# A change to a kernel

A Trainium2 kernel in raw Bass. Each change is traced through the code before it is run; then its result is given, and at the end why.

## The inputs

From the reference program:

~~~python
D_MODEL = 1024
BATCH = 1
SEQ = 512
DEPTH = 2
HEAD_DIM = 64
NSA_HEADS = 8
NSA_KV_GROUPS = 2
NSA_HPG = NSA_HEADS // NSA_KV_GROUPS
NSA_WIDTH = NSA_HEADS * HEAD_DIM
KV_WIDTH = NSA_KV_GROUPS * HEAD_DIM
CMP_BLOCK = 32
CMP_STRIDE = 16
CMP_HIDDEN = 128
SEL_BLOCK = 64
SEL_TOPK = 16
WINDOW = 512
Q_BLOCK = 128
GM_GROUPS = 8
GM_CHUNK = 128
GM_WIDTH = GM_GROUPS * HEAD_DIM
N_BRANCH = 2
D_FF = 2816
ROPE_THETA = 10000.0
EPS = 1e-6
NEG = -1e30
FORCE = 1e4
IN_SIZES = [NSA_WIDTH, 6 * KV_WIDTH, 3 * NSA_HEADS, 2 * GM_WIDTH, D_MODEL, D_MODEL]
IN_WIDTH = sum(IN_SIZES)
IN_SPLITS = np.cumsum(IN_SIZES)[:-1].tolist()
GRID_W = 64
CTX_LEN = 256
N_MIXERS = 2
N_POOL_GROUPS = 4
POOL_WINDOWS = (2, 4, 8, 16)
POOL_GROUP_DIM = D_MODEL // N_POOL_GROUPS
HEAD_DIM_2 = 128
N_Q_HEADS = D_MODEL // HEAD_DIM_2
N_KV_HEADS = 2
Q_PER_KV = N_Q_HEADS // N_KV_HEADS
QKV_DIM = (N_Q_HEADS + 2 * N_KV_HEADS) * HEAD_DIM_2
D_FF_2 = 4 * D_MODEL
N_MOD = 6
N_POOL_LAYERS = (DEPTH + 1) // 2
def setup_inputs(seed=0):
    out = dict(first_inputs(seed))
    for name, value in second_inputs(seed + 1).items():
        if name != "x":
            out[name + "_2"] = value
    return out
def setup_inputs(seed=0):
    import zlib
    import numpy as np
    out = dict(_drawn_inputs(seed))
    spreads = {}
    factors = {'cmp_pe': 7.724,
     'gm_ln_g': 4.613,
     'gm_ln_b': 4.607,
     'gm_bs': 3.21,
     'b_ada_2': 2.676,
     'g_mix_pre_2': 3.464,
     'g_mix_post_2': 2.702,
     'g_mlp_post_2': 2.881,
     'g_q_2': 8.0,
     'g_k_2': 8.0}
    for name, (base, spread) in spreads.items():
        noise = np.random.default_rng([zlib.crc32(name.encode()), seed]).standard_normal(out[name].shape)
        drawn = base * np.exp(spread * noise) if base else spread * noise
        out[name] = __import__('jax').numpy.asarray(drawn.astype(out[name].dtype))
    for name, factor in factors.items():
        out[name] = (out[name] * factor).astype(out[name].dtype)
    return out
~~~

## The kernel

This version passes the check below. Parts that the changes do not touch are left out, as marked.

~~~python
from contextlib import ExitStack
import numpy as np
import concourse.bass as bass
from concourse import mybir
F32 = mybir.dt.float32
F32R = mybir.dt.float32r
BF16 = mybir.dt.bfloat16
ALU = mybir.AluOpType
ACT = mybir.ActivationFunctionType
AX = mybir.AxisListType.X
D = 1024
KT = 8
# ... lines 13 to 30 left out
def plan():
# ... lines 32 to 34 left out
            out.append((a, idx, r0, nk, c, min(w, c0 + n - c)))
    def ffn1(l, j):
        cs = ffn_chunks(NF)
        for i, (f0, nf) in enumerate(cs):
            for p in range(0, nf, 2):
                out.append(("ffn_w_in", (l, j), 0, KT, (f0 + p) * 128, 256))
                out.append(("ffn_w_in", (l, j), 0, KT, (NF + f0 + p) * 128, 256))
            for g0, ng in ([cs[i - 1]] if i else []) + ([(f0, nf)] if i == len(cs) - 1 else []):
                cols("ffn_w_out", (l, j), g0 * 128, ng, 0, D, 2048 // ng)
    def ffn2(l):
        cs = ffn_chunks(NF2)
        for i, (f0, nf) in enumerate(cs):
            cols("w_mlp_in_2", (l,), 0, KT, f0 * 128, nf * 128, 256)
            for g0, ng in ([cs[i - 1]] if i else []) + ([(f0, nf)] if i == len(cs) - 1 else []):
                cols("w_mlp_out_2", (l,), g0 * 128, ng, 0, D, 2048 // ng)
    for l in range(2):
        ffn1(l, 0)
        cols("mix_w_in", (l,), 0, KT, 512, 512, 256)
        cols("mix_w_in", (l,), 0, KT, 1024, 256, 256)
        cols("mix_w_in", (l,), 0, KT, 0, 512, 256)
        out.append(("mix_w_in", (l,), 0, KT, 1280, 128))
        cols("mix_w_in", (l,), 0, KT, 1304, 1024, 256)
        for m in range(4):
            out.append(("mix_w_in", (l,), 0, KT, 2328 + 256 * m, 256))
            out.append(("proj_a", (l,), 0, 4, 256 * m, 256))
            out.append(("mix_w_in", (l,), 0, KT, 3352 + 256 * m, 256))
            out.append(("proj_b", (l,), 0, 4, 256 * m, 256))
        cols("w_out", (l,), 0, KT, 0, D, 256)
        ffn_start = len(out)
        ffn1(l, 1)
    def among(start, places):
        for g in (3, 2, 1, 0):
            out.insert(start + places[g], ("w_pool_2", (0,), 256 * g, 2, 0, 256))
    among(ffn_start, POOL_CONTEXT)
    SHARED[0] = ffn_start = len(out)
    ffn2(0)
    among(ffn_start, POOL_LATENTS)
    SHARED[1] = len(out)
    ffn2(0)
    cols("w_qkv_2", (0,), 0, KT, 1024, 512, 256)
    cols("w_qkv_2", (0,), 0, KT, 1024, 256, 256)
    cols("w_qkv_2", (0,), 0, KT, 0, 1024, 256)
    cols("w_qkv_2", (0,), 0, KT, 1280, 256, 256)
    cols("w_o_2", (0,), 0, KT, 0, D, 256)
# ... lines 79 to 84 stand in the diff
    out += [(2, 1, m, True, m < 2) for m in range(6)]
    return out
def vec_layout():
    at, out = 0, {}
    for name, n in (("norm_g", 48), ("ada_b", 144), ("final_g", 8), ("b_ada_2", 96), ("g_mix_pre_2", 16),
                    ("g_mix_post_2", 16), ("g_mlp_pre_2", 16), ("g_mlp_post_2", 16), ("pool_scale_2", 8),
                    ("g_q_2", 1), ("g_k_2", 1)):
        out[name] = at
        at += n
    return out, at
class Sem:
    def __init__(self, handle):
        self.handle, self.n, self.at, self.fresh = handle, 0, {}, set()
    def up(self, *event, by=1):
        assert event not in self.fresh, event
        self.fresh.add(event)
        self.n += by
        self.at[event] = self.n
        return self.handle, by
    def landed(self, *event):
        return self.up(*event, by=16)
    def again(self, *event):
        self.fresh.add(event)
        self.at[event] = self.n
    def to(self, *event):
        if COUNTING[0]:
            return self.handle, self.at.get(event, 1)
        return self.handle, self.at[event]
COUNTING = [True]
class Lane:
    def __init__(self, q):
        self.q, self.seen = q, {}
    def wait_ge(self, handle, value):
        if value > self.seen.get(id(handle), 0):
            self.seen[id(handle)] = value
            self.q.wait_ge(handle, value)
class Tally:
    def then_inc(self, *_):
        return self
    def op(self, *_, **__):
        return self
    wait_ge = matmul = transpose = activation = tensor_tensor = tensor_scalar = scalar_tensor_tensor = op
    tensor_copy = tensor_reduce = reciprocal = memset = bn_stats = bn_aggr = dma_start = op
class Space:
# ... lines 129 to 143 left out
def memory(nc, ctx):
# ... lines 145 to 149 left out
    M = Space()
    M.h = sb(ctx, "h", [128, KT, S])
    sb(ctx, "pad", [128, 8], side="right")
    lat, con, key = Space(), Space(), Space()
    M.lat, M.con, M.key = lat, con, key
# ... lines 155 to 157 left out
    M.raw = [sb(ctx, f"raw{i}", [128, 2048]) for i in range(NR)]
    M.WH = [sb(ctx, f"WH{i}", [128, 2048], F32R) for i in range(NW)]
    M.WL = [sb(ctx, f"WL{i}", [128, 2048], F32R) for i in range(NW)]
    M.araw = [sb(ctx, f"araw{i}", [128, 1024]) for i in range(NA)]
    M.cB = [sb(ctx, f"cB{i}", [128, 1024]) for i in range(2)]
    M.vec = sb(ctx, "vec", [128, (nv + 15) // 16 * 16])
    M.mods = sb(ctx, "mods", [128, 38 * 8])
    M.der = sb(ctx, "der", [128, 192])
    M.ident = sb(ctx, "ident", [128, 128])
    M.ones = sb(ctx, "ones", [128, 128])
    M.epsc = sb(ctx, "epsc", [128, 16])
    lat.scr = [sb(ctx, f"scr{i}", [128, S]) for i in range(4)]
    M.dummy = sb(ctx, "dummy", [128, 16])
    M.negm = sb(ctx, "negm", [128, 128], BF16)
    M.idb = sb(ctx, "idb", [128, 128], BF16)
    M.cneg = sb(ctx, "cneg", [128, 128], BF16)
    M.rowok = sb(ctx, "rowok", [128, 8])
    M.half = sb(ctx, "half", [128, 8])
    M.ctab = sb(ctx, "ctab", [128, 2, 32])
    M.edge = sb(ctx, "edge", [128, 4, 16])
    M.msk = sb(ctx, "msk", [128, 128])
    lat.rs = sb(ctx, "rs", [128, 16])
    M.banks = [ctx.enter_context(nc.psum_tensor(f"ps{i}", [128, 512], F32)) for i in range(8)]
    with ExitStack() as early:
        M.rows = [sb(early, f"row{j}", [128, 1024], side="right") for j in range(NE)]
    with ExitStack() as ph:
        M.hH = sb(ph, "hH", [128, 2, 4, S], F32R, side="right")
        M.hL = sb(ph, "hL", [128, 2, 4, S], F32R, side="right")
    with ExitStack() as ph:
        M.yaH = sb(ph, "yaH", [128, 4, S], F32R)
        M.yaL = sb(ph, "yaL", [128, 4, S], F32R)
# ... lines 189 to 209 left out
        M.ybH = sb(ph, "ybH", [128, 4, S], F32R)
        M.ybL = sb(ph, "ybL", [128, 4, S], F32R)
# ... lines 212 to 218 left out
        M.mH = sb(ph, "mH", [128, 8, S], F32R)
        M.mL = sb(ph, "mL", [128, 8, S], F32R)
    M.xc = sb(ctx, "xc", [128, KT, C])
    with ExitStack() as bc:
# ... lines 223 to 229 left out
        M.hHc = sb(bc, "hHc", [128, 2, 4, C], F32R)
        M.hLc = sb(bc, "hLc", [128, 2, 4, C], F32R)
        M.mac = sb(bc, "mac", [128, KT, C])
        with ExitStack() as sc:
# ... lines 234 to 236 left out
            M.sp = [sb(sc, f"s{i}", [128, S + 16], side="right") for i in range(2)]
# ... lines 238 to 240 left out
        M.ma = sb(ph, "ma", [128, KT, S])
# ... lines 242 to 245 left out
        M.KTt = sb(kv, "KTt", [128, 2, T], side="right")
        M.Vtk = sb(kv, "Vtk", [128, 6, 256], side="right")
# ... lines 248 to 257 left out
        M.Q = sb(ph, "Q", [128, 8, S])
# ... lines 259 to 265 left out
        M.Pb = [sb(ph, f"Pb{i}", [128, T]) for i in range(3)]
        M.PTb = sb(ph, "PTb", [128, 3, 3, S])
        M.st2 = sb(ph, "st2", [128, 4, 8])
# ... lines 269 to 272 left out
def build(nc, A, out):
    ctx = ExitStack()
    slots, adas = plan(), ada_plan()
    VEC, NV = vec_layout()
    with ctx:
        M = memory(nc, ctx)
# ... lines 279 to 284 left out
        ld_cB = [sem(f"ld_cB{i}") for i in range(2)]
# ... lines 286 to 298 left out
        v_one, v_wlo, v_row, v_mod, v_gain = sem("v_one"), sem("v_wlo"), sem("v_row"), sem("v_mod"), sem("v_gain")
# ... lines 300 to 328 left out
        def set_aside(*group):
            now.order.remove(bank_of[group])
        def put_back(*group):
            now.order.append(bank_of[group])
# ... lines 333 to 340 left out
        for b_, l_, m_, a1, a2 in adas:
# ... lines 342 to 356 left out
            return slots[k][3] * slots[k][5]
        def shared(k):
            return k % 2 == 1 and SHARED[0] + NW <= k < SHARED[1] + NW
        def wlo(k):
            return p_wlo.to(k) if shared(k) else v_wlo.to(k)
        def view(t, k):
            return t[k % NW][:, 0:size(k)].rearrange("p (k c) -> p k c", k=slots[k][3])
        def slot_pe(pe, want):
            k = now.pe
            assert slots[k][0] == want, (slots[k], want)
            now.pe += 1
            pe.wait_ge(*a_whi.to(k))
            pe.wait_ge(*wlo(k))
            return k
        def split_act(act, upto):
            for k in range(now.split["act"], min(upto, len(slots))):
                n = size(k)
                act.wait_ge(*ld_raw[k % NR].to(k))
                if k >= NW:
                    act.wait_ge(*mm.to("slot", k - NW))
                act.q.activation(M.WH[k % NW][:, 0:n], M.raw[k % NR][:, 0:n], ACT.Copy).then_inc(*a_whi.up(k))
                now.split["act"] = k + 1
        def split_dve(dve, upto):
            for k in range(now.split["dve"], min(upto, len(slots))):
                n = size(k)
                now.split["dve"] = k + 1
                if shared(k):
                    continue
                dve.wait_ge(*ld_raw[k % NR].to(k))
                if k >= NW:
                    dve.wait_ge(*mm.to("slot", k - NW))
                dve.wait_ge(*a_whi.to(k))
                dve.q.tensor_tensor(M.WL[k % NW][:, 0:n], M.raw[k % NR][:, 0:n], M.WH[k % NW][:, 0:n].bitcast(F32),
                                    ALU.subtract).then_inc(*v_wlo.up(k))
        def split_pool(pool, upto):
            for k in range(now.split["pool"], min(upto, len(slots))):
                n = size(k)
                now.split["pool"] = k + 1
                if not shared(k):
                    continue
                pool.wait_ge(*ld_raw[k % NR].to(k))
                pool.wait_ge(*mm.to("slot", k - NW))
                pool.wait_ge(*a_whi.to(k))
                pool.q.tensor_tensor(M.WL[k % NW][:, 0:n], M.raw[k % NR][:, 0:n], M.WH[k % NW][:, 0:n].bitcast(F32),
# ... lines 401 to 407 stand in the diff
            return ld_row[j].to(j) if j < NE else ld_araw[j % NA].to(j)
        def cond_of(j, q):
            if q == 1:
                return "ctx"
            return "c" if j < 8 * 18 else "c2"
        def rows_act(act, upto):
            for j in range(now.rows["act"], upto):
                if j == 26:
                    act.wait_ge(*ld_cB[1].to("ctx"))
                    act.q.activation(M.cB[1][:, :], M.cB[1][:, :], ACT.Silu).then_inc(*a_cB.up("ctx"))
                if j == 8 * 18:
                    act.wait_ge(*ld_cB[0].to("c2"))
                    act.q.activation(M.cB[0][:, :], M.cB[0][:, :], ACT.Silu).then_inc(*a_cB.up("c2"))
            now.rows["act"] = max(upto, now.rows["act"])
        halved = [None]
        def rows_dve(dve, upto):
            for j in range(now.rows["dve"], upto):
                b_, l_, m_, a1, a2 = adas[j // 8]
                f = j % 8
                w = row_tile(j)
                kinds = [0, 1] if a2 else [0]
                for q in kinds:
                    m = mod_col[(b_, l_, m_, q)]
                    total = M.mods[:, m + f:m + f + 1]
                    dve.wait_ge(*ld_of(j))
                    dve.wait_ge(*a_cB.to(cond_of(j, q)))
                    if q == kinds[-1]:
                        if a2:
                            dve.wait_ge(*v_row.to(j, "half", 1))
                        dve.q.scalar_tensor_tensor(
                            out=w[:, :], in0=w[:, :], scalar=1.0, in1=M.cB[q][:, :], op0=ALU.mult, op1=ALU.mult,
                            accum_out=total).then_inc(*v_row.up(j))
                        dve.wait_ge(*v_row.to(j))
                    else:
                        if halved[0] is not None:
                            dve.wait_ge(*v_row.to(*halved[0]))
                        for x in range(2):
                            cut = slice(512 * x, 512 * x + 512)
                            dve.q.scalar_tensor_tensor(
                                out=banks[6 + x][:, :], in0=w[:, cut], scalar=1.0, in1=M.cB[q][:, cut], op0=ALU.mult,
                                op1=ALU.mult, accum_out=M.half[:, x:x + 1]).then_inc(*v_row.up(j, "half", x))
                        dve.wait_ge(*v_row.to(j, "half", 1))
                        dve.q.tensor_tensor(total, M.half[:, 0:1], M.half[:, 1:2], ALU.add).then_inc(*v_row.up(j, 0))
                        halved[0] = (j, 0)
                    if f == 7:
                        bias = V("ada_b", l_ * 72 + m_ * 8) if b_ == 1 else V("b_ada_2", l_ * 48 + m_ * 8)
                        dve.wait_ge(*(v_row.to(j) if q == kinds[-1] else v_row.to(j, 0)))
# ... lines 455 to 555 left out
        def norm_pe(pe, g, p, warm=(0, 0, 0)):
            yield from sums_pe(pe, g, p, warm)
            set_aside(g, "rstd")
            for _ in range(4):
                yield
            put_back(g, "rstd")
# ... lines 562 to 647 left out
        def step_act(act, n=1):
            k = now.act
            now.act += n
            split_act(act, k + NW)
            rows_act(act, rows_after(k + n - 1))
        def step_dve(dve, n=1):
            k = now.dve
            now.dve += n
            split_dve(dve, k + NW)
            rows_dve(dve, rows_after(k + n - 1))
# ... lines 658 to 712 left out
        def ffn_act(act, g, p, nf, gated, hH):
# ... lines 714 to 728 left out
            for ci, (f0, cn) in enumerate(chunks):
                for f in range(0, cn, 2):
                    wide = ci == 0 and f == 0
                    step_act(act, 2 if wide and gated else 1)
                    if gated:
                        first(ci, f)
                        first(ci, f + 1)
                        if not wide:
                            yield
                            step_act(act)
# ... lines 739 to 745 left out
                if ci:
                    yield from second_layer(act, step_act, chunks[ci - 1][1])
            yield from second_layer(act, step_act, chunks[-1][1])
# ... lines 749 to 752 left out
        def ffn_dve(dve, g, p, nf, gated, hH, hL, sink):
# ... lines 754 to 773 left out
            def second(ci):
                cn = chunks[ci][1]
                w = 2048 // cn // 128
                for o in range(0, 8, w):
                    step_dve(dve)
# ... lines 779 to 781 left out
            for ci, (f0, cn) in enumerate(chunks):
                for f in range(0, cn, 2):
                    wide = ci == 0 and f == 0
                    step_dve(dve, 2 if wide and gated else 1)
                    if gated and not wide:
                        yield
                        step_dve(dve)
# ... lines 789 to 832 left out
        def block1_act(act, l, j):
            g = f"ffn{l}{j}"
            came = h_came(l, 2 * j)
            yield from norm_act(act, g, lat, h_tile, came, (), mod(1, l, 6 * j),
                                lambda: split_act(act, 2 if l == j == 0 else now.act + NW))
# ... lines 838 to 1007 left out
        def attention1_act(act, g, l):
            tmp, rot, vx = lat.scr[0], lat.scr[1], lat.scr[2]
            def kv_act(i):
                step_act(act)
# ... lines 1012 to 1034 left out
            for i in range(2):
                step_act(act)
# ... lines 1037 to 1039 left out
            step_act(act)
# ... lines 1041 to 1082 left out
        def attention1_dve(dve, g, l):
# ... lines 1084 to 1099 left out
            def queries_dve(i):
                step_dve(dve)
                for f in (2 * i, 2 * i + 1):
                    rope_dve(dve, (g, "q", f), bank(g, "q", f), M.q[:, f, :], tmp, rot, 0.125)
            step_dve(dve)
            blocks(0)
            step_dve(dve)
# ... lines 1107 to 1109 left out
            step_dve(dve)
# ... lines 1111 to 1132 left out
            step_dve(dve)
# ... lines 1134 to 1204 left out
        def attention1_pool(pool, g, l):
            for i in (1, 2):
# ... lines 1207 to 1210 left out
                if i == 1:
                    pool.wait_ge(*mm.to(g, "hc", 0))
                    pool.q.dma_start(M.cw[:, :, :], A["cw"][l, 1]).then_inc(*ld_cw.landed(l, 1))
# ... lines 1214 to 1220 left out
        def merge_pe(pe, g, which, m):
            xs, ready = normed_x(lat, g)
            slot_pair(pe, "mix_w_in", S, xs, ready, [(g, "z", which, 2 * m + i) for i in range(2)])
            yH, yL = (M.yaH, M.yaL) if which == 0 else (M.ybH, M.ybL)
            y = (g, "yb") if which else (g,)
            slot_pair(pe, "proj_b" if which else "proj_a", S, lambda i: (yH[:, i, :], yL[:, i, :]),
                      lambda i: (a_yhi.to(*y, i), v_ylo.to(*y, i)), [(g, "p", which, 2 * m + i) for i in range(2)])
        def gmlp_pe(pe, g):
            xs, ready = normed_x(lat, g)
            for m in range(4):
                slot_pair(pe, "mix_w_in", S, xs, ready, [(g, "uv", 2 * m + i) for i in range(2)])
            for x in range(4):
                b, free = take(g, "vt", x)
                pe.wait_ge(*free)
                for f in range(4):
                    pe.wait_ge(*a_ev.to(g, "uv", 4 + f))
                    t = pe.q.transpose(b[:, f * 128:f * 128 + 128], M.vf[:, f, x * 128:x * 128 + 128], M.ident[:, :])
                t.then_inc(*mm.up(g, "vt", x))
            merge_pe(pe, g, 0, 0)
            early = [(g, x, 0, i) for x in "zp" for i in range(2)]
            for name in early:
                set_aside(*name)
            pe.wait_ge(*p_wT.to(g))
            for f in range(4):
                b, free = take(g, "sv", f)
                pe.wait_ge(*free)
                for hf in range(2):
                    for x in range(4):
                        pe.wait_ge(*v_ln.to(g, x))
                        n = 2 * f + hf
                        t = pe.q.matmul(b[64 * hf:64 * hf + 64, x * 128:x * 128 + 128], M.vn[:, x, 64 * n:64 * n + 64],
                                        M.wT[:, n, :], start=x == 0, stop=x == 3, skip_group_check=True)
                t.then_inc(*mm.up(g, "sv", f))
            for name in early:
                put_back(*name)
        def gmlp_act(act, g):
            act.wait_ge(*mm.to(g, "v", 7, 0))
            for m in range(4):
                step_act(act)
                for f in (2 * m, 2 * m + 1):
                    d = M.uu[:, f, :] if f < 4 else M.vf[:, f - 4, :]
                    act.wait_ge(*mm.to(g, "uv", f))
                    act.q.activation(d, bank(g, "uv", f)[:, :], ACT.Gelu_apprx_tanh).then_inc(*empties(a_ev, g, "uv", f))
            for x in range(4):
# ... lines 1265 to 1271 stand in the diff
        def gmlp_dve(dve, g, l):
            for m in range(4):
                step_dve(dve)
            for i in range(2):
                dve.wait_ge(*ld_ln[i].to(l))
            for x in range(4):
                s, v, b = M.bst[:, x, :], M.vn[:, x, :], bank(g, "vt", x)
                dve.wait_ge(*mm.to(g, "vt", x))
                dve.q.bn_stats(s[:, 0:6], b[:, :]).then_inc(*v_ln.up(g, x, "stats"))
                dve.wait_ge(*v_ln.to(g, x, "stats"))
                dve.q.bn_aggr(s[:, 6:8], s[:, 0:6]).then_inc(*v_ln.up(g, x, "mean"))
                dve.wait_ge(*a_rt.to(g, "ln", x))
                dve.q.reciprocal(s[:, 9:10], s[:, 8:9]).then_inc(*v_ln.up(g, x, "inv"))
                dve.wait_ge(*v_ln.to(g, x, "inv"))
                dve.q.tensor_scalar(v, b[:, :], s[:, 6:7], s[:, 9:10], ALU.subtract, ALU.mult
                                    ).then_inc(*empties(v_ln, g, "vt", x))
                dve.wait_ge(*v_ln.to(g, "vt", x))
# ... lines 1289 to 1295 stand in the diff
                dve.wait_ge(*mm.to(g, "sv", f))
                dve.q.tensor_tensor(v, bank(g, "sv", f)[:, :].rearrange("p (a b) -> p a b", a=4),
                                    M.bsb[:, f, :].unsqueeze(1).broadcast_to([128, 4, 128]), ALU.add
                                    ).then_inc(*empties(v_ev, g, "sv", f))
                dve.wait_ge(*v_ev.to(g, "sv", f))
                dve.wait_ge(*a_ev.to(g, "uv", f))
                dve.q.tensor_tensor(M.vf[:, f, :], M.vf[:, f, :], M.uu[:, f, :], ALU.mult).then_inc(*v_ev.up(g, "uv", f))
                dve.wait_ge(*a_yhi.to(g, "yb", f))
                dve.q.tensor_tensor(M.ybL[:, f, :], M.vf[:, f, :], M.ybH[:, f, :].bitcast(F32), ALU.subtract
                                    ).then_inc(*v_ylo.up(g, "yb", f))
        def gmlp_pool(pool, g, l):
            pool.wait_ge(*mm.to(g, "v", 7, 0))
            pool.q.dma_start(M.wT[:, :, :], A["wsT"][l]).then_inc(*ld_wT.landed(l))
            pool.q.dma_start(M.bsb[:, :, :], A["bsb"][l]).then_inc(*ld_bsb.landed(l))
            for i in range(2):
                pool.wait_ge(*v_ylo.to(g, 2 + i))
                pool.q.dma_start(lat.scr[2 + i][:, :], A["lnp"][l][:, i, :]).then_inc(*ld_ln[i].landed(l))
            pool.wait_ge(*ld_wT.to(l))
            if l == 0:
                pool.wait_ge(*ld_msk.to())
            pool.q.tensor_tensor(M.wT[:, :, :], M.wT[:, :, :], M.msk[:, :].unsqueeze(1).broadcast_to([128, 8, 128]),
                                 ALU.mult).then_inc(*p_wT.up(g))
        def merged_act(act, g):
            sg = lat.scr[0]
            before = None
# ... lines 1321 to 1327 stand in the diff
                            act.wait_ge(*v_mg.to(*before))
                        act.q.activation(sg[:, :], bank(g, "z", which, f)[:, :], ACT.Sigmoid
                                         ).then_inc(*empties(a_fn, g, "z", which, f))
                        before = (g, "sum", f) if which else (g, "p", 0, f)
                        if which:
                            act.wait_ge(*v_mg.to(g, "sum", f))
                            act.q.activation(M.mH[:, f, :], lat.scr[1 + f % 2][:, :], ACT.Copy
                                             ).then_inc(*a_hhi.up(g, "m", f))
        def merged_dve(dve, g):
            sg = lat.scr[0]
# ... lines 1338 to 1344 stand in the diff
                        dve.wait_ge(*mm.to(g, "p", which, f))
                        if which == 0:
                            if m:
                                dve.wait_ge(*v_hlo.to(g, "m", f - 2))
                            dve.q.tensor_tensor(y[:, :], sg[:, :], bank(g, "p", 0, f)[:, :], ALU.mult
                                                ).then_inc(*empties(v_mg, g, "p", 0, f))
                            continue
                        dve.q.tensor_tensor(sg[:, :], sg[:, :], bank(g, "p", 1, f)[:, :], ALU.mult
                                            ).then_inc(*empties(v_mg, g, "p", 1, f))
                        dve.wait_ge(*v_mg.to(g, "p", 1, f))
                        dve.q.tensor_tensor(y[:, :], y[:, :], sg[:, :], ALU.add).then_inc(*v_mg.up(g, "sum", f))
                        dve.wait_ge(*a_hhi.to(g, "m", f))
                        dve.q.tensor_tensor(M.mL[:, f, :], y[:, :], M.mH[:, f, :].bitcast(F32), ALU.subtract
                                            ).then_inc(*v_hlo.up(g, "m", f))
        def mixer_pe(pe, l):
            g = f"mix{l}"
            drain(norm_pe(pe, g, lat, ALONE))
            attention1_pe(pe, g, l)
            gmlp_pe(pe, g)
            for m in range(4):
                for which in range(2):
                    if m or which:
                        merge_pe(pe, g, which, m)
            for m in range(4):
                slot_pair(pe, "w_out", S, lambda i: (M.mH[:, i, :], M.mL[:, i, :]),
                          lambda i: (a_hhi.to(g, "m", i), v_hlo.to(g, "m", i)), [(g, "o", 0, 2 * m + i) for i in range(2)])
        def mixer_act(act, l):
            g = f"mix{l}"
            drain(norm_act(act, g, lat, h_tile, h_came(l, 1), (), mod(1, l, 3)))
            attention1_act(act, g, l)
            gmlp_act(act, g)
            merged_act(act, g)
            for m in range(4):
                step_act(act)
        def mixer_dve(dve, l):
            g = f"mix{l}"
            drain(norm_dve(dve, g, lat, h_tile, h_came(l, 1), (),
                           lambda: gain_dve(dve, g, V("norm_g", (l * 3 + 1) * 8), 1, l, 3)))
            attention1_dve(dve, g, l)
            gmlp_dve(dve, g, l)
            merged_dve(dve, g)
            sink = add_to_h(g, mod(1, l, 5), lambda: v_mod.to(1, l, 5, 0), h_came(l, 1))
            for m in range(4):
                step_dve(dve)
                for i in range(2):
                    sink(dve, 0, 2 * m + i)
        def mixer_pool(pool, l):
            g = f"mix{l}"
            pool.wait_ge(*mm.to(f"ffn{l}0", "o", last_chunk(NF), 7))
            pool.q.dma_start(M.tab[:, :, :], A["rope1"][:, 2:4, :]).then_inc(*ld_tab.landed(l))
            pool.q.dma_start(M.cw[:, :, :], A["cw"][l, 0]).then_inc(*ld_cw.landed(l, 0))
            pool.q.dma_start(M.pe[:, :, :], A["pe"][l]).then_inc(*ld_pe.landed(l))
            pool.q.dma_start(M.w2[:, :], A["w2"][l]).then_inc(*ld_w2.landed(l))
# ... lines 1398 to 1405 left out
        def pool_tiles(p):
            if p is lat:
                return M.hp, M.gH, M.gL, M.sp
# ... lines 1409 to 1455 left out
        def pooled_act(act, p, came, busy):
# ... lines 1457 to 1461 left out
            for f, grp, odd in pool_steps():
# ... lines 1463 to 1469 left out
                if odd:
                    yield
                    step_act(act)
# ... lines 1473 to 1479 left out
        def pooled_dve(dve, p, came):
            g, N = tag(p) + "pool", p.N
            hp, gH, gL, sp = pool_tiles(p)
# ... lines 1483 to 1489 left out
            for f, grp, odd in pool_steps():
# ... lines 1491 to 1494 left out
                sums, x = sp[turn], hp[:, f, 8:N + 8]
# ... lines 1496 to 1513 left out
                if odd:
                    yield
                    step_dve(dve)
# ... lines 1517 to 1519 left out
        def pooled_pool(pool, p):
            g, N = tag(p) + "pool", p.N
            hp, _, _, sp = pool_tiles(p)
# ... lines 1523 to 1526 left out
            for f, grp, odd in pool_steps():
                src, lo, hi = hp[:, f, :], 0, N + 16
                pool.wait_ge(*a_xhi.to(g, f))
                for lev in range(grp + 1):
# ... lines 1531 to 1533 left out
                    d = sp[turn]
# ... lines 1535 to 1600 left out
        def context_pool(pool):
            pool.wait_ge(*mm.to("mix1", "o", 0, 7))
            pool.q.dma_start(M.xc[:, :, :], A["ctxT"]).then_inc(*ld_xc.landed())
# ... lines 1604 to 1708 left out
        def keys_pe(pe):
# ... lines 1710 to 1712 left out
            slot_pair(pe, "w_qkv_2", C, xs, ready, [("kc0", "raw"), ("kc1", "raw")])
# ... lines 1714 to 1721 left out
        def keys_act(act):
# ... lines 1723 to 1725 left out
            step_act(act)
            for name in ("kc0", "kc1"):
                head_in_act(act, p, name, V("g_k_2", 0, 1), (name, "raw"))
            yield
            step_act(act)
# ... lines 1731 to 1734 left out
        def keys_dve(dve):
            g, p = "ctxkey", key
            gain_dve(dve, g, V("g_mix_pre_2", 8), 2, 1, 0, 1)
            dve.wait_ge(*mm.to("latmlp0", "o", last_chunk(NF2), 7))
            yield from norm_dve(dve, g, p, x_tile(con), x_after(con, "ctxmlppost"), ())
            step_dve(dve)
            yield
            step_dve(dve)
            values_dve(dve, g, p, 0)
            yield
            for name in ("kc0", "kc1"):
                head_root_dve(dve, p, name)
            for i, name in enumerate(("kc0", "kc1")):
                head_out_dve(dve, p, name, key_dst(p, i), False)
        def keys_pool(pool):
            yield from norm_pool(pool, "ctxkey", key, mod(2, 1, 0, 1))
            step_pool(pool)
            yield
            step_pool(pool)
            yield
        def latents_on_pe(pe):
            yield from mlp2_pe(pe, "latmlp0", lat)
            yield from norm_pe(pe, "latatt", lat)
        def latents_on_act(act):
            act.wait_ge(*v_h.to("ctxmlppost", 7))
            yield from mlp2_act(act, "latmlp0", lat)
            yield from norm_act(act, "latatt", lat, h_tile, x_after(lat, "latmlp0post"), (), mod(2, 1, 0))
        def latents_on_dve(dve):
            yield from mlp2_dve(dve, "latmlp0", lat, 0, 0, x_after(lat, "latpoolpost"))
            gain_dve(dve, "latatt", V("g_mix_pre_2", 8), 2, 1, 0)
            yield from norm_dve(dve, "latatt", lat, h_tile, x_after(lat, "latmlp0post"), ())
        def latents_on_pool(pool):
            yield from mlp2_pool(pool)
            yield from norm_pool(pool, "latatt", lat, mod(2, 1, 0))
        BATCHES = [("kl0", "kl1")] + [(f"q{2 * m}", f"q{2 * m + 1}") for m in range(4)]
        UNITS2 = [(hh, qt) for hh in range(8) for qt in range(4)]
        U2 = len(UNITS2)
        SC = 128 ** -0.5
        def head_dst(name):
            return key_dst(lat, int(name[2])) if name[0] == "k" else M.Q[:, int(name[1]), :]
        def attention2_pe(pe):
            xs, ready = normed_x(lat, "latatt")
            def finish(names):
                for name in names:
                    head_pe(pe, lat, name)
                for name in names:
# ... lines 1781 to 1788 stand in the diff
            pe.wait_ge(*v_hn.to("kl1"))
            pe.wait_ge(*v_ev.to("latatt", "Vt", 1))
            for u in range(U2 + 3):
                if u < U2:
                    hh, qt = UNITS2[u]
                    pe.wait_ge(*v_hn.to(f"q{hh}"))
                    for part in range(2):
                        b, free = take("s2", u, part)
                        pe.wait_ge(*free)
                        pe.q.matmul(b[:, 0:384], M.Q[:, hh, 128 * qt:128 * qt + 128],
                                    M.KTt[:, hh // 4, 384 * part:384 * part + 384], start=True, stop=True
                                    ).then_inc(*mm.up("s2", u, part))
                if u >= 3:
                    value2_pe(pe, u - 3)
                if 2 <= u < U2 + 2:
                    for part in range(2):
                        b, free = take("t2", u - 2, part)
                        pe.wait_ge(*free)
                        pe.wait_ge(*p_scl.to("s2", u - 2))
                        for x in range(3):
                            c = 3 * part + x
                            t = pe.q.transpose(b[:, 128 * x:128 * x + 128], M.Pb[(u - 2) % 3][:, 128 * c:128 * c + 128],
                                               M.ident[:, :])
                        t.then_inc(*mm.up("t2", u - 2, part))
        def value2_pe(pe, u):
            hh, qt = UNITS2[u]
            if qt < 3:
                return
            to = banks[6 + hh % 2]
            if hh >= 2:
                pe.wait_ge(*a_ev.to("y2", hh - 2))
            for x in range(6):
                if x % 3 == 0:
                    pe.wait_ge(*(a_ev.to("t2", u, 1) if x else v_ev.to("t2", u, 0)))
                t = pe.q.matmul(to[:, :], M.Vtk[:, x, 128 * (hh // 4):128 * (hh // 4) + 128],
                                M.PTb[:, (2 * hh + x // 3) % 3, x % 3, :], start=x == 0, stop=x == 5)
                if x % 3 == 2:
                    t.then_inc(*mm.up("v2", hh, x // 3))
        def pt_user(hh, part):
            n = 2 * hh + part - 3
            return mm.to("v2", n // 2, n % 2) if n >= 0 else (mm.handle, 0)
        def attention2_act(act):
            def finish(names):
                for name in names:
# ... lines 1833 to 1835 left out
            for n, names in enumerate(BATCHES):
                step_act(act)
                if n:
                    finish(BATCHES[n - 1])
                for name in names:
                    head_in_act(act, lat, name, V("g_q_2" if n else "g_k_2", 0, 1), (name, "raw"))
            step_act(act)
# ... lines 1843 to 1870 left out
        def attention2_dve(dve):
# ... lines 1872 to 1876 left out
            for n, names in enumerate(BATCHES):
                step_dve(dve)
                if n:
                    finish(BATCHES[n - 1])
            step_dve(dve)
# ... lines 1882 to 1914 left out
        def attention2_pool(pool):
            pool.wait_ge(*mm.to("latmlp0", "o", last_chunk(NF2), 7))
            pool.q.dma_start(M.tab2[:, :, :], A["rope2"]).then_inc(*ld_tab2.landed())
# ... lines 1918 to 1925 left out
                slot_pair(pe, "w_o_2", S, lambda i: (lat.nH[:, i, :], lat.nL[:, i, :]),
                          lambda i: (a_yhi.to("y2", i), v_ylo.to("y2", i)), [("wo", 2 * m + i) for i in range(2)])
            drain(norm_pe(pe, "wopost", lat, ALONE[0:2] + (0,)))
            drain(norm_pe(pe, "latmlp1", lat, AFTER_POST))
            drain(mlp2_pe(pe, "latmlp1", lat))
        def rest_act(act):
            for m in range(4):
                step_act(act)
                for o in (2 * m, 2 * m + 1):
                    copy_act(act, ("wo", o), M.ma[:, o, :], bank("wo", o)[:, :], ())
            drain(post_act(act, "wopost", lat, lambda i: M.ma[:, i, :], lambda i: a_ev.to("wo", i), ()))
            drain(norm_act(act, "latmlp1", lat, h_tile, x_after(lat, "wopost"), (), mod(2, 1, 3)))
            drain(mlp2_act(act, "latmlp1", lat))
        def rest_dve(dve):
            for m in range(4):
                step_dve(dve)
            drain(post_dve(dve, "wopost", lat, lambda i: M.ma[:, i, :], lambda i: a_ev.to("wo", i),
                           V("g_mix_post_2", 8), mod(2, 1, 2), v_mod.to(2, 1, 2, 0), x_after(lat, "latmlp0post")))
            drain(mlp2_in_dve(dve, "latmlp1", lat, 1, x_after(lat, "wopost"), 0))
            drain(mlp2_dve(dve, "latmlp1", lat, 1, 0, x_after(lat, "wopost")))
        def rest_pool(pool):
            now.pool += 4
            drain(norm_pool(pool, "latmlp1", lat, mod(2, 1, 3)))
            drain(mlp2_pool(pool))
        def beside_network(n):
            return 0 if n < 9 else 1 + (n % 3 == 0)
        def beside_context(n):
            return 1 + (n % 3 == 1)
        def beside_latents(n):
            return 0 if n < 32 else 1
        def pe_program(pe):
            pe.wait_ge(*v_one.to("ones"))
            pe.wait_ge(*ld_id.to())
            for l in range(2):
                drain(block1_pe(pe, l, 0))
                mixer_pe(pe, l)
                if l == 0:
                    drain(block1_pe(pe, l, 1))
            weave(block1_pe(pe, 1, 1), context_pe(pe), beside_network)
            weave(mlp2_pe(pe, "ctxmlp", con), latents_pe(pe), beside_context)
            weave(latents_on_pe(pe), keys_pe(pe), beside_latents)
            attention2_pe(pe)
            rest_pe(pe)
        def act_program(act):
# ... lines 1970 to 1976 stand in the diff
                mixer_act(act, l)
                if l == 0:
                    drain(block1_act(act, l, 1))
            weave(block1_act(act, 1, 1), context_act(act), beside_network)
            weave(mlp2_act(act, "ctxmlp", con), latents_act(act), beside_context)
            weave(latents_on_act(act), keys_act(act), beside_latents)
            attention2_act(act)
            rest_act(act)
        def dve_program(dve):
            dve.q.memset(M.ones[:, :], 1.0).then_inc(*v_one.up("ones"))
            dve.q.memset(M.epsc[:, :], EPS).then_inc(*v_one.up("eps"))
            dve.wait_ge(*ld_vec.to())
            dve.wait_ge(*ld_id.to())
            for l in range(2):
                drain(block1_dve(dve, l, 0))
                mixer_dve(dve, l)
                if l == 0:
                    drain(block1_dve(dve, l, 1))
            weave(block1_dve(dve, 1, 1), context_dve(dve), beside_network)
            weave(mlp2_dve(dve, "ctxmlp", con, 0, 1, x_after(con, "ctxpoolpost")), latents_dve(dve), beside_context)
            weave(latents_on_dve(dve), keys_dve(dve), beside_latents)
            attention2_dve(dve)
            rest_dve(dve)
        def pool_program(pool):
            pool.wait_ge(*ld_vec.to())
            for l in range(2):
                drain(block1_pool(pool, l, 0))
                mixer_pool(pool, l)
                if l == 0:
                    drain(block1_pool(pool, l, 1))
            weave(block1_pool(pool, 1, 1), context_pool(pool), beside_network)
            weave(mlp2_pool(pool), latents_pool(pool), beside_context)
            weave(latents_on_pool(pool), keys_pool(pool), beside_latents)
            attention2_pool(pool)
            rest_pool(pool)
        def sp_program(sp):
            def raw(k):
                n = size(k)
                if k >= NR:
                    sp.wait_ge(*a_whi.to(k - NR))
                    sp.wait_ge(*wlo(k - NR))
                src = A["wst"][offs[k]:offs[k] + 128 * n].rearrange("(p n) -> p n", p=128)
                sp.q.dma_start(M.raw[k % NR][:, 0:n], src).then_inc(*ld_raw[k % NR].landed(k))
# ... lines 2020 to 2028 stand in the diff
                sp.q.dma_start(row_tile(j)[:, :], A["ast"][j]).then_inc(*ld.landed(j))
            sp.q.dma_start(M.vec[:, 0:NV], A["vec"]).then_inc(*ld_vec.landed())
            sp.q.dma_start(M.ident[:, :], A["ident"]).then_inc(*ld_id.landed())
            sp.q.dma_start(M.h[:, :, :], A["xT"]).then_inc(*ld_h.landed())
            sp.q.dma_start(M.cB[0][:, :], A["cb"]).then_inc(*ld_cB[0].landed("c"))
            for j in range(16):
                row(j)
            for k in range(NR):
                raw(k)
            sp.q.dma_start(M.negm[:, :], A["negm"]).then_inc(*ld_negm.landed())
            sp.q.dma_start(M.idb[:, :], A["idb"]).then_inc(*ld_idb.landed())
            sp.q.dma_start(M.cneg[:, :], A["cneg"]).then_inc(*ld_cneg.landed())
            sp.q.dma_start(M.rowok[:, 0:4], A["rowok"]).then_inc(*ld_rowok.landed())
            sp.q.dma_start(M.ctab[:, :, :], A["crope"]).then_inc(*ld_ctab.landed())
            sp.q.dma_start(M.msk[:, :], A["msk"]).then_inc(*ld_msk.landed())
            sp.q.dma_start(M.edge[:, :, :], A["edge"]).then_inc(*ld_edge.landed())
            for k in range(NR, NR + NW - 1):
# ... lines 2046 to 2051 stand in the diff
                    row(loaded)
                    loaded += 1
            for i in range(8):
                sp.wait_ge(*v_h.to("latmlp1post", i))
                sp.q.dma_start(out[:, i, :], M.h[:, i, :]).then_inc(*st_out[i].landed())
            for i in range(8):
                sp.wait_ge(*st_out[i].to())
        COUNTING[0] = True
        begin()
        for program in (pe_program, act_program, dve_program, pool_program, sp_program):
            program(Lane(Tally()))
        assert now.pe == now.act == now.dve == now.pool == len(slots), (now.pe, now.act, now.dve, now.pool, len(slots))
        COUNTING[0] = False
        begin()
        block = ctx.enter_context(nc.Block())
        block.tensor(lambda g: pe_program(Lane(g)))
        block.scalar(lambda g: act_program(Lane(g)))
        block.vector(lambda g: dve_program(Lane(g)))
        block.gpsimd(lambda g: pool_program(Lane(g)))
        block.sync(lambda g: sp_program(Lane(g)))
def tables():
    f = np.float32
    c = {}
    c["ident"] = np.eye(128, dtype=f)
    inv = (1.0 / (f(10000.0) ** (np.arange(0, 64, 2, dtype=f) / f(64)))).astype(f)
    p = np.arange(128)
    sign = np.where((p % 64) < 32, -1.0, 1.0).astype(f)[:, None]
    def rope(pos):
        ang = (pos.astype(f)[None, :] * inv[p % 32][:, None]).astype(f)
        return np.cos(ang).astype(f), (np.sin(ang).astype(f) * sign).astype(f)
    co, si = rope(np.arange(S))
    c["rope1"] = np.stack([co * f(0.125), si * f(0.125), co, si], 1).reshape(128, 4, S).astype(f)
    ce = np.arange(31) * 16 + 31
    cc, cs_ = rope(np.concatenate([ce, ce[-1:]]))
    c["crope"] = np.stack([cc, cs_], 1).astype(f)
    inv2 = np.power(f(10000.0), -np.arange(0, 64, 2, dtype=f) / f(64)).astype(f)
    t = np.arange(S)
    pos = np.where(p[:, None] < 64, (t // 64)[None, :], (t % 64)[None, :]).astype(f)
    ang = (pos * inv2[p % 32][:, None]).astype(f)
    c["rope2"] = np.stack([np.cos(ang).astype(f), np.sin(ang).astype(f) * sign], 1).astype(f)
    q, k = np.arange(128)[:, None], np.arange(128)[None, :]
    c["negm"] = np.where(k <= q, 0.0, -1e30).astype(f)
    c["msk"] = (k >= q).astype(f)
    n = np.arange(32)
    cn = np.full((128, 4, 32), -1e30, f)
# ... lines 2097 to 2112 left out
def kernel(**inputs):
# ... lines 2114 to 2145 left out
    for n, a in (("cb", I["c"]), ("cb2", I["c_2"]), ("cbc", I["c_ctx_2"])):
# ... lines 2147 to 2158 left out
    A = {}
    for n, a in arrays.items():
        A[n] = nc.dram_tensor(f"in_{n}", a.shape, _mybir.dt.from_np(a.dtype), kind="ExternalInput").ap()
    out = nc.dram_tensor("out_0", (128, 8, S), F32, kind="ExternalOutput").ap()
    build(nc, A, out)
# ... lines 2164 to 2166 left out
~~~

## The check

Each version is built for the chip and then run in the instruction-level simulator with its race detector on. The run must end, and the outputs must be finite and agree with the reference within bounds. A version can fail by a data race, a semaphore race, a deadlock, NaN or inf, wrong values, a read of memory that it has not written, or a refusal by the build. The simulator fills memory that was never written with NaN and refuses most reads of bytes that still belong to an earlier tile.

## Change 1, to the kernel above

~~~diff
--- before.py
+++ after.py
@@ -79,6 +79,7 @@
     ffn2(1)
     return out
 SHARED = [0, 0]
+CHANGE = 8 * 18 - 16
 def ada_plan():
     out = [(1, l, m, True, False) for l in range(2) for m in range(9)]
     out += [(2, 0, m, True, True) for m in range(6)]
@@ -401,7 +402,8 @@
                                      ALU.subtract).then_inc(*p_wlo.up(k))
         def rows_after(k):
             idle = max(0, min(k, SHARED[1] - 1) - SHARED[0] + 1)
-            return min(8 * len(adas), 17 + k - idle)
+            late = min(2, max(0, k - CHANGE + 1))
+            return min(8 * len(adas), 17 + k - idle - late)
         def row_tile(j):
             return M.rows[j] if j < NE else M.araw[j % NA]
         def ld_of(j):
@@ -1265,7 +1267,8 @@
                 s = M.bst[:, x, :]
                 act.wait_ge(*v_ln.to(g, x, "mean"))
                 act.q.activation(s[:, 8:9], s[:, 7:8], ACT.Sqrt, bias=M.epsc[:, 0:1]).then_inc(*a_rt.up(g, "ln", x))
-            step_act(act, 2)
+            step_act(act)
+            step_act(act)
             for f in range(4):
                 act.wait_ge(*v_ev.to(g, "uv", f))
                 act.q.activation(M.ybH[:, f, :], M.vf[:, f, :], ACT.Copy).then_inc(*a_yhi.up(g, "yb", f))
@@ -1289,7 +1292,8 @@
                 dve.q.tensor_tensor(v, v, lat.scr[2][:, :], ALU.mult).then_inc(*v_ln.up(g, x, "gain"))
                 dve.wait_ge(*v_ln.to(g, x, "gain"))
                 dve.q.tensor_tensor(v, v, lat.scr[3][:, :], ALU.add).then_inc(*v_ln.up(g, x))
-            step_dve(dve, 2)
+            step_dve(dve)
+            step_dve(dve)
             dve.wait_ge(*ld_bsb.to(l))
             for f in range(4):
                 v = M.vf[:, f, :].rearrange("p (a b) -> p a b", a=4)
@@ -1321,7 +1325,8 @@
             for m in range(4):
                 for which in range(2):
                     if m or which:
-                        step_act(act, 2)
+                        step_act(act)
+                        step_act(act)
                     for f in (2 * m, 2 * m + 1):
                         act.wait_ge(*mm.to(g, "z", which, f))
                         if before is not None:
@@ -1338,7 +1343,8 @@
             for m in range(4):
                 for which in range(2):
                     if m or which:
-                        step_dve(dve, 2)
+                        step_dve(dve)
+                        step_dve(dve)
                     for f in (2 * m, 2 * m + 1):
                         y = lat.scr[1 + f % 2]
                         dve.wait_ge(*a_fn.to(g, "z", which, f))
@@ -1781,8 +1787,12 @@
                     head_spread_pe(pe, lat, name)
             for n, names in enumerate(BATCHES):
                 slot_pair(pe, "w_qkv_2", S, xs, ready, [(name, "raw") for name in names])
+                for name in names:
+                    set_aside(name, "raw")
                 if n:
                     finish(BATCHES[n - 1])
+                for name in names:
+                    put_back(name, "raw")
             slot_pair(pe, "w_qkv_2", S, xs, ready, [("latatt", "v", i) for i in range(2)])
             values_pe(pe, "latatt", lat)
             finish(BATCHES[-1])
@@ -1970,7 +1980,6 @@
             act.wait_ge(*ld_cB[0].to("c"))
             act.q.activation(M.cB[0][:, :], M.cB[0][:, :], ACT.Silu).then_inc(*a_cB.up("c"))
             act.wait_ge(*v_one.to("eps"))
-            split_act(act, 2)
             act.wait_ge(*ld_vec.to())
             for l in range(2):
                 drain(block1_act(act, l, 0))
@@ -2020,9 +2029,6 @@
             def row(j):
                 if j == 26:
                     sp.q.dma_start(M.cB[1][:, :], A["cbc"]).then_inc(*ld_cB[1].landed("ctx"))
-                if j == 8 * 18 + 1:
-                    sp.wait_ge(*v_row.to(8 * 18 - 1))
-                    sp.q.dma_start(M.cB[0][:, :], A["cb2"]).then_inc(*ld_cB[0].landed("c2"))
                 if j >= NE + NA:
                     sp.wait_ge(*v_row.to(j - NA))
                 ld = ld_row[j] if j < NE else ld_araw[j % NA]
@@ -2046,6 +2052,9 @@
                 raw(k)
             loaded = 16
             for k in range(len(slots)):
+                if k == CHANGE:
+                    sp.wait_ge(*v_row.to(8 * 18 - 1))
+                    sp.q.dma_start(M.cB[0][:, :], A["cb2"]).then_inc(*ld_cB[0].landed("c2"))
                 if k + NR + NW - 1 < len(slots):
                     raw(k + NR + NW - 1)
                 while loaded < min(rows_after(k) + NA - 1, 8 * len(adas)):
~~~

### Trace

1. Hunks in order.
 - `CHANGE = 8 * 18 - 16` = 128, a slot index.
 - `rows_after`: subtracts `late`, 0 to 2, which paces ada rows on ACT, DVE and SP.
 - `gmlp_act`, `gmlp_dve`, `merged_act`, `merged_dve`: one step of 2 becomes two steps of 1 (WH, WL, `mm` "slot" waits, row pacing).
 - `attention2_pe`: raw banks are set aside around `finish` (`now.order`, PSUM banks).
 - `act_program`: `split_act(act, 2)` removed.
 - `row`: wait and DMA of `cb2` removed; SP loop: the same pair added at `k == CHANGE` (cB[0], `ld_cB[0]`, `v_row`).

2. Slot numbers. In `ffn1`, 22 chunks of f give 22 slots of `ffn_w_in`. Chunks of 8, 4 or 2 each give ng/2 slots of `ffn_w_out`, 11 in all if `ffn_chunks` (left out) uses such sizes. So 33 per ffn. The mixer has 2+1+2+1+4+16+4 = 30. A layer is 96. Layer 1's first ffn is 96..128 and its mixer 129..158. `SHARED[0]` = 192+4 = 196, so `idle` is 0 at 128.

3. `rows_after`: k=127 gives 144, k=128 gives 17+128-1 = 144, k=129 gives 17+129-2 = 144, k=130 gives 145. It never decreases. Rows 0..143 use condition `c`; row 144 is the first with `c2`, so it moves from step 128 to step 130.

4. Can SP hang at `sp.wait_ge(*v_row.to(8 * 18 - 1))`? Before k=128, SP has issued rows below 144+NA-1 and raws through 126+NR+NW. Row 143 is among them, and the last such row, 142+NA, waits only `v_row` 142. DVE reaches row 143 in step 127 at the latest, whose split needs raws through 126+NW and `mm` slot 126. Nothing there needs SP past k=128. No cycle.

5. Can ACT hang at `act.wait_ge(*ld_cB[0].to("c2"))`? It is now met in step 130, in the mixer, after ACT has issued its share of slots through 129. The DMA needs DVE step 127, which is earlier work. ACT's splits for steps 128 and 129 read raws that SP issued long before. Closed.

6. Is the write of cB[0] ordered against its readers? The last reader of the old condition is row 143, whose instruction carries `v_row.up(j)`. SP waits on that before issuing. Row 143's own `a_cB.to("c")` orders ACT's earlier in-place Silu before the DMA. Then ACT waits for 32 on `ld_cB[0]` (16 for "c", 32 for "c2"), the full count, which is what the Trainium skill's DMA page requires. DVE row 144 waits `a_cB.to("c2")`. Row 144 loads before cB, as before, but it only fills an `araw` tile and keeps `v_row.to(j - NA)`. No race.

7. Are the delayed modulations ready for their consumers? Group (2,0,m) completes when 15+k reaches 152+8m: k=137 for m=0, 153 for m=2, 177 for m=5. The context work is woven into slots from 159, and its mlp comes from 196. Group (2,1,0..1) needs 208 rows: k=193. From k=195 to 231 the count stays at 210 (it was 212), still at least 208. Keys and `latatt` come after 232. The gate, 216 rows, needs 17+k-36-2 >= 216, k=237, and 240 rows need k=261; `rest_dve` uses them after slot 264. No DVE wait falls on its own later row.

8. Half rows use banks 6 and 7 until row 207, now ending at step 193 instead of 191. The lines that form the bank order are left out, so membership of 6 and 7 cannot be read. The printed direct user, `value2_pe`, comes after `v_hn.to("kl1")`, far past DVE step 193. No conflict shows.

9. Two single steps: the second, at k+1, splits slot k+NW and so waits `mm.to("slot", k)`, which the old step of 2 did not need yet. Could that be circular? In `gmlp_act`, slot k is (z,0,0). `gmlp_pe` issues it after the vt transposes and before sv. Its banks were last used by uv or vt groups, released by ACT `a_ev` or by DVE's `empties(v_ln, g, "vt", x)`. ACT's Sqrt and DVE's whole ln loop both precede the new steps. Slot k itself was split NW-1 steps earlier. Closed for both engines.

10. In `merged_*`, group s now waits for z of group s before its Sigmoid work. With pairs in sequence z,p,z,p and a ring of six banks (the smaller case), z of group s reuses the pair of p of group s-2, released by `v_mg` in group s-2; with eight it reuses z of group s-2, released by `a_fn`. Middle trip m=1, which=0: z takes the banks of (p,0,0..1), released by DVE in m=0, which=0. First trip m=0, which=1: z takes sv banks in the six-bank case, released by `v_ev` in `gmlp_dve`. The last trip m=3, which=1 has the same distance. PE's preceding p groups need Sigmoid releases and `yb` halves already issued. No cycle.

11. `set_aside(name, "raw")` uses the key given to `slot_pair`, so `bank_of` can hold it. For n=0 the pair is removed and appended at once. For n=1, say order after the raw pair is [c,d,K0,K1,a,b]; a,b are removed and `finish(kl)` takes from c,d,K0,K1, exactly the banks it met first before. A, b are appended afterwards. The printed ACT loop runs `finish(n-1)` before `head_in_act(n)`, so keeping `finish` off a,b avoids a wait on later ACT work. With four takes, raw of n=2 then gets c,d, whose users belong to `finish(kl)`, already ahead on ACT and DVE. The next finish gets K0,K1,a,b; a,b are drained in `head_in_act` of n=1. Last trip n=4 leaves c,d first for v, users of `finish` of n=4. `take` still returns a `free` event. The bodies of `finish` on ACT and DVE are left out, but nothing printed closes a cycle.

12. Removed `split_act(act, 2)`: is slot 0 still split? `norm_act` gets `lambda: split_act(act, 2 if l == j == 0 else ...)`, which was empty work before and now performs slots 0 and 1. `now.split` keeps each slot to one event. The waits `ld_raw[0]` and `ld_raw[1]` travel inside `split_act`. SP issues these raws after rows 0..15, and any row wait there depends on DVE rows and `a_cB` "c", issued earlier on ACT. Where `norm_act` calls the lambda, and where `block1_dve` first splits, is left out; a DVE split placed ahead of something ACT needs before the lambda could hang, and no printed line shows that.

13. The riskiest new access is the `cb2` DMA into cB[0], closed by the `v_row` 143 wait in front of it and the `a_cB` "c2" wait behind it. The moved steps wait on older PE work, and the bank rotation keeps its release waits. What remains is the unseen early split order. The forecast is a pass.

Verdict before the run: it passes the check (chance of passing: 86 in 100).

### Result

The version passed the check. It also gave the right result on a Trainium2 chip.

## Why change 1 passed

A near version deadlocked:

~~~text
DeadlockException: Deadlock detected!
simulate(): machine quiescent with 54 timeline(s) still parked — deadlock:
  core 0 I-20159: parked on SemWait { wait: SyncWait { sync_type: semaphore, id: 123, ant_name: Some("ld_raw0"), wait_mode: sem_ge_imm, wait_value: Some(1072), wait_reg: None }, receive_overhead_ns: 8 }
  core 0 I-25171: parked on SemWait { wait: SyncWait { sync_type: semaphore, id: 123, ant_name: Some("ld_raw0"), wait_mode: sem_ge_imm, wait_value: Some(1072), wait_reg: None }, receive_overhead_ns: 11 }
[cut]
~~~

From that version to this one:

~~~diff
--- before.py
+++ after.py
@@ -80,5 +80,5 @@
     return out
 SHARED = [0, 0]
-CHANGE = 8 * 18 - 17
+CHANGE = 8 * 18 - 16
 def ada_plan():
     out = [(1, l, m, True, False) for l in range(2) for m in range(9)]
~~~

The easiest place to break is SP's `sp.wait_ge(*v_row.to(8 * 18 - 1))` at `k == CHANGE`: it stands before that trip's `raw(k + NR + NW - 1)`, so DVE must finish row 143 with raws already issued. `CHANGE = 8 * 18 - 16` keeps it right. `rows_after(127)` is 144, so row 143 runs in step 127, whose `split_dve(dve, k + NW)` reads raws through slot 126+NW; SP has issued them through 126+NR+NW.

With 127, `late` starts one slot sooner. `rows_after` is 143 at k=126, 127 and 128, and 144 only at k=129. Row 143 now waits behind step 129's split, which needs slot 128+NW, while SP stops having issued only through 125+NR+NW. That fails when NR is 2 or less.

The message fits: `ld_raw0` at 1072 is the 67th landing of 16, so slot 66*NR; with NR=2 that is slot 132, and setting 128+NW equal to 132 gives NW=4. `NR` and `NW` are not printed; these values are inferred. The two parked instructions shown, of 54, are likely the ACT and DVE splits of slot 132. The rule comes from the code: a wait in SP's in-order program must not depend on a raw that SP issues after it.

The trace in hindsight. The forecast was right. Step 4 decided it, with correct bounds: raws needed through 126+NW, issued through 126+NR+NW. Step 5 is false where it says steps 128 and 129 read "raws that SP issued long before": step 129 needs slot 128+NW, which with the inferred NR=2 and NW=4 is 132, the last raw issued before SP's wait. It also omits slot 133, which ACT's step 130 splits before its "c2" wait and SP issues just after the DMA; that still closes.

Steps 8 to 12 rested on left-out lines or assumed bank orders. The pass settles, for the simulator, the early split order and the bank rotation; the right chip result agrees.

To carry over. When a wait moves into an in-order DMA loop, find the consumer step that satisfies it, and compare the last load that this step's earlier work needs with the last load issued before the wait. Recompute this when a pacing formula shares the constant.
